# A change to a kernel

A Trainium2 kernel in raw Bass. Each change is traced through the code before it is run; then its result is given, and at the end why.

## The inputs

From the reference program:

~~~python
D_MODEL = 1024
BATCH = 1
SEQ = 256
DEPTH = 1
MEM_LEN = 256
DA_HEADS = 4
DA_QK_DIM = 64
DA_V_DIM = 2 * DA_QK_DIM
DA_QK_WIDTH = DA_HEADS * 2 * DA_QK_DIM
DA_WIDTH = DA_HEADS * DA_V_DIM
Q_BLOCK = 128
HG_HEADS = 4
HG_K = 128
HG_V = 128
HG_WIDTH = HG_HEADS * HG_K
HG_CHUNK = 64
CA_HEADS = 4
CA_DIM = 128
CA_WIDTH = CA_HEADS * CA_DIM
N_BRANCH = 3
IN_WIDTHS = (DA_QK_WIDTH, DA_QK_WIDTH, DA_WIDTH,
             HG_WIDTH, HG_WIDTH, HG_HEADS * HG_V, HG_HEADS * HG_V,
             CA_WIDTH, N_BRANCH * D_MODEL)
IN_TOTAL = sum(IN_WIDTHS)
N_EXPERTS = 16
N_GROUPS = 4
EXPERTS_PER_GROUP = N_EXPERTS // N_GROUPS
TOP_K = 2
D_EXPERT = 512
EPS = 1e-6
kernel_name = "hybrid_diffattn_hgrn2_memxattn_groupmoe"
_drawn_inputs = setup_inputs
def setup_inputs(seed: int = 0) -> dict:
    key = jax.random.key(seed)
    ks = jax.random.split(key, 20)
    f32 = jnp.float32
    D = D_MODEL
    n = lambda k, shape, s: jax.random.normal(k, shape, f32) * s
    return {
        "x": n(ks[0], (BATCH, SEQ, D), 1.0),
        "mem": n(ks[1], (BATCH, MEM_LEN, D), 1.0),
        "g_mix": 1.0 + n(ks[2], (DEPTH, D), 0.02),
        "w_in": n(ks[3], (DEPTH, D, IN_TOTAL), D ** -0.5),
        "da_lambda": n(ks[4], (DEPTH, 4, DA_QK_DIM), 0.1),
        "da_sub_g": 1.0 + n(ks[5], (DEPTH, DA_V_DIM), 0.02),
        "hg_lower_bounds": n(ks[6], (DEPTH, HG_WIDTH), 0.1),
        "hg_out_g": 1.0 + n(ks[7], (DEPTH, HG_V), 0.02),
        "g_mem": 1.0 + n(ks[8], (DEPTH, D), 0.02),
        "w_mem_kv": n(ks[9], (DEPTH, D, 2 * CA_WIDTH), D ** -0.5),
        "w_branch": n(ks[10], (DEPTH, N_BRANCH, DA_WIDTH, D), DA_WIDTH ** -0.5),
        "w_out": n(ks[11], (DEPTH, D, D), 0.5 * D ** -0.5),
        "g_ffn": 1.0 + n(ks[12], (DEPTH, D), 0.02),
        "w_router": n(ks[13], (D, N_EXPERTS), D ** -0.5),
        "router_bias": n(ks[14], (N_EXPERTS,), 0.01),
        "w_exp_gate": n(ks[15], (DEPTH, N_EXPERTS, D, D_EXPERT), D ** -0.5),
        "w_exp_up": n(ks[16], (DEPTH, N_EXPERTS, D, D_EXPERT), D ** -0.5),
        "w_exp_down": n(ks[17], (DEPTH, N_EXPERTS, D_EXPERT, D), 0.5 * D_EXPERT ** -0.5),
        "g_final": 1.0 + n(ks[18], (D,), 0.02),
    }
def setup_inputs(seed=0):
    import zlib
    import numpy as np
    out = dict(_drawn_inputs(seed))
    spreads = {}
    factors = {'da_lambda': 58.724,
     'hg_out_g': 20.341,
     'g_mem': 8.0,
     'g_final': 8.447,
     'da_sub_g': 5.471,
     'g_ffn': 3.359}
    for name, (base, spread) in spreads.items():
        noise = np.random.default_rng([zlib.crc32(name.encode()), seed]).standard_normal(out[name].shape)
        drawn = base * np.exp(spread * noise) if base else spread * noise
        out[name] = __import__('jax').numpy.asarray(drawn.astype(out[name].dtype))
    for name, factor in factors.items():
        out[name] = (out[name] * factor).astype(out[name].dtype)
    return out
~~~

## The kernel

This version passes the check below. Parts that the changes do not touch are left out, as marked.

~~~python
from contextlib import ExitStack
import concourse.bass as bass
from concourse import mybir
ALU = mybir.AluOpType
ACT = mybir.ActivationFunctionType
AX_X = mybir.AxisListType.X
F32 = mybir.dt.float32
F32R = mybir.dt.float32r
I32 = mybir.dt.int32
P = 128
SEQ = 256
TT = SEQ // P
D = 1024
KT = D // P
HEADS = 4
W = 512
WT = W // P
QK = 64
HALF = W
# ... lines 20 to 22 left out
N_EXPERTS = 16
PAIRS = N_EXPERTS // 2
GROUPS = 4
SLOTS = P // 2
ROUNDS = SEQ // SLOTS
SLOT = 4096
RING = 4
# ... lines 30 to 32 left out
IN_BLOCK = {"hg_f": 4, "hg_q": 3, "hg_i": 5, "hg_g": 6, "da_q": 0, "da_k": 1, "da_v": 2,
            "ca_q": 7, "gate_da0": 8, "gate_da1": 9, "gate_hg0": 10, "gate_hg1": 11,
            "gate_ca0": 12, "gate_ca1": 13}
UNITS = ["hg_f", "hg_q", "hg_i", "hg_g", "da_q", "da_k", "da_v", "mv", "mk", "ca_q",
         "gate_hg0", "gate_hg1", "gate_da0", "gate_da1", "gate_ca0", "w_hg", "gate_ca1",
         "w_da", "w_ca", "w_out0", "w_out1"]
NU = len(UNITS)
TURNED = {"hg_f", "hg_q", "da_q", "da_k", "mk", "ca_q"}
BRANCH = {"w_da": 0, "w_hg": 1, "w_ca": 2}
JOBS = []
# ... lines 43 to 50 left out
def side_work(job):
    work = []
# ... lines 53 to 56 left out
    if job in (11, 12):
# ... lines 58 to 66 left out
    if 13 <= job < 13 + HEADS:
        work.append(("ca_o", job - 13))
    if 12 <= job < 12 + HEADS:
        work.append(("ca_t", job - 12))
    if 11 <= job < 11 + HEADS:
# ... lines 72 to 77 stand in the diff
    chunks = [(n, q) for n in range(NJ) for q in range(PARTS[n])]
    done = 0
# ... lines 80 to 92 left out
def build(nc, x_in, mem_in, g_mix, w_in, da_lambda, da_sub_g, lower, out_g, g_mem, w_mem_kv,
          w_branch, w_out, g_ffn, w_router, router_bias, w_gate, w_up, w_down, g_final, out):
    with ExitStack() as ctx:
        def sem(name):
            return ctx.enter_context(nc.semaphore(name))
        bank = [ctx.enter_context(nc.psum_tensor(f"bank{i}", [P, 512], F32)) for i in range(8)]
        KIB = 256
        arena = ctx.enter_context(nc.sbuf_tensor("arena", [P, 207 * KIB + KIB // 2], F32))
        base = nc.sbuf_base - (207 * KIB + KIB // 2) * 4
        def at_(name, kib, *shape, dt=F32):
            return nc.alloc_sbuf_tensor_at(name, [P, *shape], dt, offset=base + int(kib * 1024))
# ... lines 104 to 106 left out
        act_hi = at_("act_hi", 72, KT, SEQ, dt=F32R)
        act_lo = at_("act_lo", 80, KT, SEQ, dt=F32R)
# ... lines 109 to 111 left out
        mem = at_("mem", 140, TT, D)
# ... lines 113 to 125 left out
        gain = at_("gain", 192, D)
# ... lines 127 to 129 left out
        ident = at_("ident", 200.5, P)
# ... lines 131 to 134 left out
        small = at_("small", 205.25, 160)
        wr = at_("wr", 205.875, KT, N_EXPERTS)
        bias_r = at_("bias_r", 206.375, N_EXPERTS)
        lower_t = at_("lower_t", 206.4375, HEADS)
        ints = at_("ints", 206.5, SLOTS, dt=I32)
        lam_in = at_("lam_in", 156, 4, QK)
        normed = at_("normed", 120, TT, D)
        mem_n = at_("mem_n", 128, TT, D)
        q_da = at_("q_da", 132, HEADS, SEQ)
        k_da = at_("k_da", 136, HEADS, SEQ)
        mem_hi = at_("mem_hi", 140, KT, SEQ, dt=F32R)
        mem_lo = at_("mem_lo", 120, KT, SEQ, dt=F32R)
        mk_t = at_("mk_t", 144, HEADS, SEQ)
        q_ca = at_("q_ca", 140, HEADS, SEQ)
        merged = at_("merged", 140, TT, D)
        o_hg = at_("o_hg", 148, TT, HEADS, P)
        p_ca_t = at_("p_ca_t", 170, TT, SEQ)
# ... lines 152 to 164 stand in the diff
        ones = p_da_t[:, P:2 * P]
        slot_no = p_da_t[:, 2 * P:2 * P + SLOTS]
        falling = p_da_t[:, 3 * P - N_EXPERTS:3 * P]
        route = p_da[:, :, :].rearrange("p m s -> p (m s)")
        PAD = N_EXPERTS + 2
        note = route[:, 320:580]
        def route_buf(n, cols=N_EXPERTS):
            return route[:, n * TT * PAD:(n + 1) * TT * PAD].rearrange("p (t e) -> p t e", t=TT)[:, :, 0:cols]
        score, hot, sel, msel, eq, hot1, comb, slot_of = (route_buf(i) for i in range(8))
        comb_p, slot_of_p = route_buf(6, PAD), route_buf(7, PAD)
        ss_x, v_x, y_x, n_x = (small[:, i:i + 2] for i in (0, 2, 4, 6))
        lam_c, nlam_c = small[:, 8:9], small[:, 9:10]
        lam_w = small[:, 10:16]
        mx = small[:, 16:24]
        sm = small[:, 24:32]
        ss_h, v_h, y_h, n_h = (small[:, i:i + 8] for i in (32, 40, 48, 56))
# ... lines 181 to 196 stand in the diff
        dve_step = sem("dve_step")
        act_step = sem("act_step")
        squares_done, normed_ready = sem("squares_done"), sem("normed_ready")
        turned_done, turned_read = sem("turned_done"), sem("turned_read")
        rest_read = sem("rest_read")
# ... lines 202 to 204 left out
        dve_read = sem("dve_read")
# ... lines 206 to 220 left out
        logits_done, logits_exp, hot_ready, rank_done, routed = (
            sem(n) for n in ("logits_done", "logits_exp", "hot_ready", "rank_done", "routed"))
# ... lines 223 to 230 left out
        out_ready, stored = sem("out_ready"), sem("stored")
        silu_ready, shifted = sem("silu_ready"), sem("shifted")
        def bcast(src, *dims):
            return src.partition_broadcast(P)
        def jobs_with(n):
            return 1 + max(i for i, (u, _) in enumerate(JOBS) if u == UNITS[n])
        def expert_slot(m):
# ... lines 238 to 244 stand in the diff
        def chunk_used_by(g):
            n = max(j for j in range(NJ) if sum(PARTS[:j]) <= g)
# ... lines 247 to 249 left out
        def chunk_of(n, q):
            u, half = JOBS[n]
            w = slot[UNITS.index(u) % RING][:, :].rearrange("p (k n) -> p k n", n=D if u in BRANCH else W)
            if u in TURNED:
                return w[:, :, q * P:(q + 1) * P], "p (k n) -> p k n", P
            if u in BRANCH:
                return w[:, 2 * q:2 * q + 2, half * HALF:(half + 1) * HALF], "p (k n) -> p k n", W
            return w[:, 2 * q:2 * q + 2, :], "p (k n) -> p k n", W
        def split_rest(eng, n, q):
            g = chunk_no(n, q)
            src, as_, width = chunk_of(n, q)
            eng.wait_ge(hi_ready, g + 1)
            eng.tensor_tensor(w_lo[g % 4][:, :].rearrange(as_, n=width), src,
                              w_hi[g % 4][:, :].bitcast(F32).rearrange(as_, n=width), ALU.subtract)\
               .then_inc(lo_ready[g % 2], 1)
# ... lines 265 to 267 left out
        def _(sp):
            w_in_v = w_in.rearrange("(k p) (b n) -> p b k n", p=P, n=W)
            w_kv_v = w_mem_kv.rearrange("(k p) (b n) -> p b k n", p=P, n=W)
# ... lines 271 to 279 stand in the diff
                if n >= RING:
                    sp.wait_ge(job_done, jobs_with(n - RING))
                if u in IN_BLOCK:
                    src = w_in_v[:, IN_BLOCK[u]]
                elif u in ("mk", "mv"):
                    src = w_kv_v[:, 0 if u == "mk" else 1]
                elif u in BRANCH:
                    src = w_branch[BRANCH[u]].rearrange("(k p) n -> p k n", p=P)
                else:
                    src = w_out_v[:, int(u[-1])]
                dst = slot[n % RING][:, :].rearrange("p (k n) -> p k n", n=src.shape[-1])
                sp.dma_start(dst, src).then_inc(slot_loaded[n % RING], 16)
            def load_quad(quad, first):
                for m in range(6 * QUAD):
                    pair, kind, e = m // 6, m % 6 // 2, m % 2
                    w = (w_gate, w_up, w_down)[kind]
                    s = expert_slot(m)
                    if isinstance(quad, int) and quad == 0 and m < 8:
                        if m == 0:
                            sp.wait_ge(job_done, jobs_with(UNITS.index("w_hg")))
                            sp.wait_ge(day_done, 2)
                            sp.wait_ge(cao_done, HEADS)
                        elif m < 6:
                            sp.wait_ge(job_done, jobs_with(UNITS.index(
                                {1: "w_da", 2: "w_ca", 4: "w_ca", 3: "w_out0", 0: "w_out1"}[s])))
                    else:
                        sp.wait_ge(unit_done, quad * 24 + (m + 1 - 8))
                    src = w[bass.ds((first + pair) * 2 + e, 1)].rearrange("a (k p) n -> p (a k) n", p=P)
# ... lines 308 to 322 left out
        def _(pool):
            steps = [0]
            def then(ins):
                steps[0] += 1
                ins.then_inc(pool_step, 1)
                pool.wait_ge(pool_step, steps[0])
            then(pool.memset(ident[:, :], 0.0))
            pool.affine_select(out=ident[:, :], in_=ident[:, :], compare_op=ALU.not_equal, fill=1.0, base=0,
                               pattern=[[-1, P]], channel_multiplier=1).then_inc(consts_made, 1)
            then(pool.memset(masks[:, :], 1.0))
            for l, m in enumerate(LEVELS[1:8]):
                v = masks[:, l * 64:(l + 1) * 64].rearrange("p (b j) -> p b j", j=m)
                then(pool.affine_select(out=v, in_=v, compare_op=ALU.is_ge, fill=0.0, base=0,
                                        pattern=[[-2 * m, 64 // m], [0, m]], channel_multiplier=1))
                then(pool.affine_select(out=v, in_=v, compare_op=ALU.is_ge, fill=0.0, base=m - 1,
                                        pattern=[[2 * m, 64 // m], [0, m]], channel_multiplier=-1))
# ... lines 339 to 344 left out
            pool.affine_select(out=distance[:, P:3 * P], in_=distance[:, P:3 * P], compare_op=ALU.is_ge,
                               fill=NEG, base=P, pattern=[[-1, SEQ]], channel_multiplier=1)\
                .then_inc(consts_made, 1)
            for q in (0, 2):
                split_rest(pool, 0, q)
            for what, n, q in ORDER:
# ... lines 351 to 364 stand in the diff
            def then(ins):
# ... lines 366 to 372 stand in the diff
                      (lower_t[:, :], lower.rearrange("l (h p) -> p (l h)", p=P)),
                      (wr[:, :, :], w_router.rearrange("(k p) n -> p k n", p=P))]
            for dst, src in smalls:
                act.dma_start(dst, src, allow_slow_non_contiguous=dst.shape[-1] == HEADS)\
                    .then_inc(small_loaded, 16)
            n_square = [0]
            def squares(src, loaded=None):
                for t in range(TT):
                    if loaded:
                        act.wait_ge(loaded[t], 16)
                    n_square[0] += 1
                    act.activation(tmp[:, :], src[:, t, :], ACT.Square, accum_out=ss_x[:, t:t + 1])\
                        .then_inc(squares_done, 1)
                    act.wait_ge(squares_done, n_square[0])
            def split_chunk(n, q):
# ... lines 388 to 413 stand in the diff
            copies = {"hg_i": v_hg, "da_q": q_da, "da_k": k_da, "da_v": v_da, "mk": mk_t, "mv": mv, "ca_q": q_ca}
            def read_job(n):
                u, _ = JOBS[n]
# ... lines 417 to 425 left out
                elif u in ("hg_q", "hg_g"):
                    if u == "hg_q":
                        act.wait_ge(normed_ready, 4)
# ... lines 429 to 434 left out
                else:
                    if u == "gate_ca1":
                        act.wait_ge(dve_read, 2)
# ... lines 438 to 440 left out
            for what, n, k in ORDER:
                if what == "split":
                    split_chunk(n, k)
                elif what == "read":
                    if n in ACT_JOBS:
                        read_job(n)
                    if JOBS[n][0].startswith("w_out"):
                        half = int(JOBS[n][0][-1])
                        act.wait_ge(dve_read, 7 + half)
                        for t in range(TT):
                            n_square[0] += 1
                            act.activation(tmp[:, 0:W], x[:, t, half * W:(half + 1) * W], ACT.Square,
                                           accum_out=ss_half[:, 2 * half + t:2 * half + t + 1])\
                                .then_inc(squares_done, 1)
                            act.wait_ge(squares_done, n_square[0])
                elif what == "turn_merge":
                    act.wait_ge(dao_done, HEADS)
                    act.dma_start(gain[:, :], bcast(g_ffn[0])).then_inc(gffn_loaded, 16)
                    for b in range(4):
                        round_turned(act_hi, 2 * b, 4 + b, 9 + b)
                elif what == "side":
# ... lines 462 to 468 stand in the diff
                                       ACT.Copy).then_inc(hgy_read, 1)
                    if kind == "da_s":
# ... lines 471 to 479 left out
                    if kind == "da_t":
                        act.wait_ge(dat_done, k + 1)
                        act.activation(p_da_t[:, :], bank[7][:, 0:384], ACT.Copy).then_inc(dat_read, 1)
                    if kind == "da_y":
                        act.wait_ge(day_done, k + 1)
                        act.activation(flat(y_hi[0])[:, k * 512:(k + 1) * 512], bank[4 + 2 * k][:, :],
                                       ACT.Copy).then_inc(day_read, 1)
# ... lines 487 to 495 left out
                    if kind == "ca_t":
                        act.wait_ge(cat_done, k + 1)
                        act.activation(flat(p_ca_t), bank[6][:, :], ACT.Copy).then_inc(cat_read, 1)
# ... lines 499 to 516 stand in the diff
                for c in range(2):
                    act.wait_ge(pick_done, g * 2 + (c + 1))
                    act.activation(picked[:, 4 * c:4 * c + 4, :],
                                   bank[6 + c][:, :].rearrange("p (k s) -> p k s", k=4),
                                   ACT.Copy).then_inc(pick_read, 1)
            def pair(r, p):
                i = r * PAIRS + p
                act.wait_ge(ct_done, i + 1)
                act.activation(hot_t[:, :], bank[4][:, 0:SEQ], ACT.Copy).then_inc(ct_read, 1)
                act.wait_ge(unit_done, i * 6 + 2)
                act.activation(sig[:, :], bank[0][:, :], ACT.Sigmoid).then_inc(gate_sig, 1)
                read_pick(r * (PAIRS + 1) + p + 1)
                act.wait_ge(a_done, i + 1)
                act.activation(a_t[:, :, :], bank[0][:, :].rearrange("p (a s) -> p a s", a=WT),
                               ACT.Copy).then_inc(a_read, 1)
# ... lines 532 to 552 left out
        def _(pe):
            pe.wait_ge(consts_made, 1)
            def turn(src, banks, first):
                last = None
                for b in banks:
                    for k in (2 * (b - first), 2 * (b - first) + 1):
                        for t in range(TT):
                            c = (k % 2) * SEQ + t * P
                            last = pe.transpose(bank[b][:, c:c + P], src[:, t, k * P:(k + 1) * P], ident[:, :])
                    last.then_inc(turned_done, 1)
# ... lines 563 to 706 left out
            def turn_merge():
                pe.wait_ge(day_rest, 2)
                pe.wait_ge(cao_rest, HEADS)
                for b in range(4):
                    if b % 2 == 0:
                        pe.wait_ge(merged_ready, 3 + b // 2)
                    for k in (2 * b, 2 * b + 1):
                        for t in range(TT):
                            c = (k % 2) * SEQ + t * P
# ... lines 716 to 721 stand in the diff
                elif what == "turn_merge":
                    turn_merge()
                elif what == "side":
                    kind = n
# ... lines 726 to 731 stand in the diff
                        hg_o(k)
                    elif kind == "hg_y":
# ... lines 734 to 753 left out
                    elif kind == "ca_s":
                        ca_s(k)
                    elif kind == "ca_t":
# ... lines 757 to 777 stand in the diff
                pe.wait_ge(hots_ready, g + 1)
                if not isinstance(g, int) or g > 0:
# ... lines 780 to 788 stand in the diff
                kn = KT if kind < 2 else WT
                ws = []
                for e in range(2):
                    m = 6 * j + 2 * kind + e
                    s = expert_slot(m)
                    pe.wait_ge(slot_loaded[s], expert_count(quad, m))
# ... lines 795 to 841 left out
            def round_(r):
                pick(r * (PAIRS + 1))
# ... lines 844 to 849 stand in the diff
            with pe.If(many > SLOTS):
                with pe.Fori(1, ROUNDS) as r:
                    round_(r)
        @block.vector
        def _(dve):
            steps = [0]
            def then(ins):
                steps[0] += 1
                ins.then_inc(dve_step, 1)
# ... lines 859 to 897 stand in the diff
            then(dve.tensor_reduce(lam_w[:, 0:2], prod, AX_X, ALU.add))
            dve.tensor_tensor(lb_w[:, 0:4], lower_t[:, :], lower_t[:, :], ALU.subtract).then_inc(lam_ready, 1)
            dve.wait_ge(lam_exp, 2)
            then(dve.tensor_tensor(lam_w[:, 4:5], lam_w[:, 2:3], lam_w[:, 3:4], ALU.subtract))
            then(dve.tensor_scalar(lam_c, lam_w[:, 4:5], LAM_INIT, None, ALU.add))
            then(dve.tensor_scalar(nlam_c, lam_c, -1.0, None, ALU.mult))
            then(dve.reciprocal(lb_w[:, 8:12], lb_w[:, 4:8]))
# ... lines 905 to 911 stand in the diff
                n = HEADS * SEQ // (2 * m)
                whole = source[:, 0:2 * n].rearrange("p (b r) -> p b r", r=2)
                left, right = (whole[:, :, i:i + 1].to_broadcast([P, n, m]) for i in range(2))
# ... lines 915 to 918 left out
            def job_work(n):
                u, half = JOBS[n]
                b = [bank[2 * (n % 2)], bank[2 * (n % 2) + 1]]
                if u in BRANCH:
# ... lines 923 to 925 left out
                    dve.wait_ge(act_read, ACT_JOBS.index(JOBS.index((f"gate_{name}{half}", 0))) + 1)
                    cols = slice(half * HALF, (half + 1) * HALF)
# ... lines 928 to 933 left out
                    last.then_inc(dve_read, 1)
                    dve.wait_ge(dve_read, n - sum(j < n for j in ACT_JOBS) + 1)
                    if name != "hg":
# ... lines 937 to 939 left out
                        dve.wait_ge(merged_ready, 2 * ["da", "ca"].index(name) + half + 1)
# ... lines 941 to 946 left out
                else:
# ... lines 948 to 955 left out
                    elif u == "hg_q":
# ... lines 957 to 960 left out
                        dve.engine_nop().then_inc(hg_ready, 1)
# ... lines 962 to 981 left out
            totals = {1: flat(f_t), 2: tot[:, :], 4: flat(cross), 8: tot[:, :], 16: flat(cross),
                      32: tot[:, :], 64: flat(cross), 128: tot[:, :]}
# ... lines 984 to 990 stand in the diff
                    if m == 0:
                        dve.wait_ge(consts_made, 2)
# ... lines 993 to 1008 left out
                    dve.engine_nop().then_inc(hg_ready, 1)
# ... lines 1010 to 1061 left out
                elif kind == "ca_o":
                    dve.wait_ge(cao_read, k + 1)
                    rest_of_y(2, slice(k * SEQ, (k + 1) * SEQ), bank[7][:, 0:SEQ]).then_inc(cao_rest, 1)
# ... lines 1065 to 1075 left out
            for what, n, k in ORDER:
# ... lines 1077 to 1080 left out
                elif what == "turn_merge":
                    for b in range(4):
                        rest_turned(act_hi, act_lo, 2 * b, 4 + b, 9 + b)
                elif what == "side":
# ... lines 1085 to 1102 stand in the diff
                                   ALU.add))
            sel_g = sel.rearrange("p t (g e) -> p t g e", g=GROUPS)
            duo = note[:, 0:TT * GROUPS * 6].rearrange("p (t g c) -> p t g c", t=TT, g=GROUPS)
# ... lines 1106 to 1121 left out
            dve.tensor_tensor(hot, hot1, eq, ALU.add).then_inc(hot_ready, 1)
            dve.wait_ge(hot_ready, 1)
            then(dve.tensor_tensor(comb, score, hot, ALU.mult))
            both = note[:, 128:130]
            then(dve.tensor_reduce(both, comb, AX_X, ALU.add))
            then(dve.reciprocal(both, both))
# ... lines 1128 to 1136 stand in the diff
            dve.engine_nop().then_inc(scat_read, 1)
            def stage(g, p, picked_before, turned_before):
                shape = [P, TT, 2, SLOTS]
                s_v = hot_s.rearrange("p t (e s) -> p t e s", e=2)
                c_v = hot_c.rearrange("p t (e s) -> p t e s", e=2)
                cols = bass.ds(p * 2, 2)
# ... lines 1143 to 1145 left out
                dve.tensor_tensor(s_v, slot_no.unsqueeze(1).unsqueeze(1).to_broadcast(shape),
                                  slot_of_p[:, :, cols].unsqueeze(3).to_broadcast(shape), ALU.is_equal)\
                    .then_inc(hots_ready, 1)
# ... lines 1149 to 1155 stand in the diff
                g = r * (PAIRS + 1) + p
                stage(g + 1, p + 1, g * 2 + 2, i + 1)
# ... lines 1158 to 1162 left out
                for t in range(TT):
                    for c in range(2):
                        cols = slice(c * 512, (c + 1) * 512)
# ... lines 1166 to 1178 left out
            with dve.If(many > SLOTS):
                with dve.Fori(1, ROUNDS) as r:
                    dve.tensor_scalar(slot_of, slot_of, -float(SLOTS), None, ALU.add).then_inc(shifted, 1)
                    dve.wait_ge(shifted, r)
# ... lines 1183 to 1189 stand in the diff
_LAYER = {"w_in", "w_mem_kv", "w_branch", "w_out", "w_exp_gate", "w_exp_up", "w_exp_down"}
def kernel(**inputs):
# ... lines 1192 to 1207 left out
~~~

## The check

Each version is built for the chip and then run in the instruction-level simulator with its race detector on. The run must end, and the outputs must be finite and agree with the reference within bounds. A version can fail by a data race, a semaphore race, a deadlock, NaN or inf, wrong values, a read of memory that it has not written, or a refusal by the build. The simulator fills memory that was never written with NaN and refuses most reads of bytes that still belong to an earlier tile.

## Change 1, to the kernel above

~~~diff
--- before.py
+++ after.py
@@ -72,6 +72,8 @@
         work.append(("ca_s", job - 11))
     if job == 16:
         work += [("da_y", 0), ("da_y", 1)]
+    if JOBS[job][0] == "w_out0":
+        work += [("x2_t", 0), ("logits", 0)]
     return work
 def schedule():
     order = []
@@ -152,13 +154,15 @@
         y_hi = {b: at_(f"y{b}_hi", kib, HEADS, SEQ, dt=F32R) for b, kib in ((1, 164), (0, 188), (2, 184))}
         y_lo = {b: at_(f"y{b}_lo", kib, HEADS, SEQ, dt=F32R) for b, kib in ((1, 172), (0, 192), (2, 148))}
         x2_t = at_("x2_t", 72, KT, SEQ)
-        xn = at_("xn", 120, TT, D)
+        xg = at_("xg", 140, TT, D)
+        xn_hi = at_("xn_hi", 120, TT, D, dt=F32R)
+        xn_lo = at_("xn_lo", 80, TT, D, dt=F32R)
         picked = at_("picked", 128, KT, P)
         a_t = at_("a_t", 132, WT, P)
         sig = at_("sig", 134, W)
         down_s = at_("down_s", 136, D)
         act_s = at_("act_s", 184, W)
-        hot_s = at_("hot_s", 186, TT, P)
+        hot_s = at_("hot_s", 186, TT, P, dt=F32R)
         hot_c = at_("hot_c", 187, TT, P)
         hot_t = at_("hot_t", 188, SEQ)
         before = p_da_t[:, 0:P]
@@ -181,16 +185,21 @@
         lb_w = small[:, 64:80]
         ss_half = small[:, 80:84]
         warm = small[:, 84:85]
+        nscale = small[:, 86:88]
+        gain_t = [small[:, 112 + 8 * i:120 + 8 * i] for i in range(3)]
         mxc = small[:, 96:104]
         smc = small[:, 104:112]
         slot_loaded = [sem(f"slot{i}_loaded") for i in range(len(slot))]
         x_loaded = [sem(f"x{t}_loaded") for t in range(TT)]
+        first_loaded = [sem(f"first{q}_loaded") for q in range(4)]
         hi_ready = sem("hi_ready")
         lo_ready = [sem("lo_ready_pool"), sem("lo_ready_dve")]
         chunk_used = sem("chunk_used")
-        mem_loaded, gmix_loaded, gmem_loaded, gffn_loaded, gfin_loaded = (
-            sem(n) for n in ("mem_loaded", "gmix_loaded", "gmem_loaded",
-                             "gffn_loaded", "gfin_loaded"))
+        mem_loaded, gains_loaded, gffn_loaded, gfin_loaded = (
+            sem(n) for n in ("mem_loaded", "gains_loaded", "gffn_loaded", "gfin_loaded"))
+        warm_ready = sem("warm_ready")
+        root_ready = sem("root_ready")
+        xg_ready, xn_ready, xn_rest = sem("xg_ready"), sem("xn_ready"), sem("xn_rest")
         small_loaded = sem("small_loaded")
         consts_made = sem("consts_made")
         pool_step = sem("pool_step")
@@ -238,7 +247,7 @@
             return E_SLOTS[m % 8]
         def expert_count(quad, m):
             s = E_SLOTS[m % 8]
-            before_it = sum(n % RING == s for n in range(NU)) if s < RING else 0
+            before_it = sum(n % RING == s for n in range(1, NU)) if s < RING else 0
             return quad * 48 + 16 * (before_it + m // 8 + 1)
         def chunk_no(n, q):
             return sum(PARTS[:n]) + q
@@ -271,9 +280,14 @@
             w_out_v = w_out.rearrange("(k p) (b n) -> p b k n", p=P, n=W)
             for t in range(TT):
                 sp.dma_start(x[:, t, :], x_in[0, t * P:(t + 1) * P, :]).then_inc(x_loaded[t], 16)
+            for q in range(4):
+                part = chunk_of(0, q)[0]
+                sp.dma_start(part, w_in_v[:, IN_BLOCK[UNITS[0]], :, q * P:(q + 1) * P])\
+                    .then_inc(first_loaded[q], 16)
+            sp.wait_ge(small_loaded, 16 * 6)
             for n, u in enumerate(UNITS):
-                if n == 1:
-                    sp.wait_ge(small_loaded, 16 * 6)
+                if n == 0:
+                    continue
                 if n == 2:
                     sp.dma_start(mem[:, :, :], mem_in.rearrange("b (t p) d -> p (b t) d", p=P))\
                         .then_inc(mem_loaded, 16)
@@ -351,14 +365,29 @@
                 if what == "split" and chunk_no(n, q) % 2 == 0:
                     split_rest(pool, n, q)
             pool.wait_ge(dao_done, HEADS)
-            then(pool.iota(ints[:, 0:SLOTS], pattern=[[1, SLOTS]], base=0, channel_multiplier=0))
+            then(pool.iota(ints[:, 0:SLOTS], pattern=[[1, SLOTS]], base=1, channel_multiplier=0))
             then(pool.tensor_copy(slot_no, ints[:, 0:SLOTS]))
             then(pool.iota(ints[:, 0:N_EXPERTS], pattern=[[-1, N_EXPERTS]], base=N_EXPERTS, channel_multiplier=0))
             then(pool.tensor_copy(falling, ints[:, 0:N_EXPERTS]))
             then(pool.memset(ones, 1.0))
             then(pool.affine_select(out=before, in_=ones, compare_op=ALU.is_gt, fill=0.0, base=0,
                                     pattern=[[1, P]], channel_multiplier=-1))
-            pool.memset(route, -1.0).then_inc(consts_made, 1)
+            pool.memset(route, 0.0).then_inc(consts_made, 1)
+            pool.wait_ge(turned_done, 12)
+            pool.wait_ge(gffn_loaded, 16)
+            for half in range(2):
+                cols = slice(half * HALF, (half + 1) * HALF)
+                pool.wait_ge(dve_read, 7 + half)
+                pool.tensor_tensor(xg[:, :, cols], x[:, :, cols],
+                                   gain[:, cols].unsqueeze(1).to_broadcast([P, TT, HALF]), ALU.mult)\
+                    .then_inc(xg_ready, 1)
+            for t in range(TT):
+                pool.wait_ge(xn_ready, t + 1)
+                if t == 0:
+                    pool.wait_ge(xg_ready, 2)
+                then(pool.tensor_scalar(xg[:, t, :], xg[:, t, :], y_x[:, t:t + 1], None, ALU.mult))
+                pool.tensor_tensor(xn_lo[:, t, :], xg[:, t, :], xn_hi[:, t, :].bitcast(F32), ALU.subtract)\
+                    .then_inc(xn_rest, 1)
         @block.scalar
         def _(act):
             steps = [0]
@@ -366,7 +395,11 @@
                 steps[0] += 1
                 ins.then_inc(act_step, 1)
                 act.wait_ge(act_step, steps[0])
-            act.dma_start(gain[:, :], bcast(g_mix[0])).then_inc(gmix_loaded, 16)
+            for dst, g in zip(gain_t, (g_mix, g_mem, g_ffn)):
+                act.dma_start(dst, g.rearrange("l (k p) -> p (l k)", p=P), allow_slow_non_contiguous=True)\
+                    .then_inc(gains_loaded, 16)
+            act.wait_ge(warm_ready, 1)
+            act.activation(warm, warm, ACT.Sigmoid)
             smalls = [(sub_gain[:, :], bcast(da_sub_g[0])), (hg_gain[:, :], bcast(out_g[0])),
                       (bias_r[:, :], bcast(router_bias)),
                       (lam_in[:, :, :], bcast(da_lambda[0])),
@@ -388,26 +421,43 @@
                 g = chunk_no(n, q)
                 src, as_, width = chunk_of(n, q)
                 un = UNITS.index(JOBS[n][0])
-                act.wait_ge(slot_loaded[un % RING], 16 * (un // RING + 1))
+                if n == 0:
+                    act.wait_ge(first_loaded[q], 16)
+                else:
+                    act.wait_ge(slot_loaded[un % RING], 16 * (un // RING + (un % RING > 0)))
                 if g >= 4:
                     act.wait_ge(*chunk_used_by(g - 4))
                 act.activation(w_hi[g % 4][:, :].rearrange(as_, n=width), src, ACT.Copy).then_inc(hi_ready, 1)
-            def round_turned(dst, k0, b, count):
+            def round_turned(dst, k0, b, count, gains=None):
                 act.wait_ge(turned_done, count)
-                act.activation(dst[:, k0:k0 + 2, :], bank[b][:, :].rearrange("p (k s) -> p k s", k=2),
-                               ACT.Copy).then_inc(turned_read, 1)
+                if gains is None:
+                    last = act.activation(dst[:, k0:k0 + 2, :],
+                                          bank[b][:, :].rearrange("p (k s) -> p k s", k=2), ACT.Copy)
+                else:
+                    for k in range(2):
+                        last = act.activation(dst[:, k0 + k, :], bank[b][:, k * SEQ:(k + 1) * SEQ], ACT.Copy,
+                                              scale=gains[:, k0 + k:k0 + k + 1])
+                last.then_inc(turned_read, 1)
+            def norm_tile(src, dst, n):
+                act.wait_ge(root_ready, n)
+                act.activation(dst[:, 0, :], src[:, 0, :], ACT.Copy, scale=y_x[:, 0:1])\
+                    .then_inc(normed_ready, 1)
             squares(x, x_loaded)
-            for q in range(4):
-                split_chunk(0, q)
+            split_chunk(0, 0)
+            norm_tile(x, normed, 1)
+            split_chunk(0, 1)
+            act.wait_ge(gains_loaded, 16 * 3)
             for b in range(4):
-                round_turned(act_hi, 2 * b, b, b + 1)
+                round_turned(act_hi, 2 * b, b, b + 1, gain_t[0])
+            split_chunk(0, 2)
+            split_chunk(0, 3)
             act.wait_ge(lam_ready, 1)
             act.activation(lam_w[:, 2:4], lam_w[:, 0:2], ACT.Exp).then_inc(lam_exp, 1)
             act.activation(lb_w[:, 4:8], lb_w[:, 0:4], ACT.Exp).then_inc(lam_exp, 1)
+            act.wait_ge(mem_loaded, 16)
             act.wait_ge(normed_ready, 2)
-            act.dma_start(gain[:, :], bcast(g_mem[0])).then_inc(gmem_loaded, 16)
-            act.wait_ge(mem_loaded, 16)
             squares(mem)
+            norm_tile(mem, mem_n, 2)
             def halves(dst):
                 return [dst[:, 0:512], dst[:, 512:1024]]
             flat = lambda b: b[:, :, :].rearrange("p a s -> p (a s)")
@@ -462,7 +512,10 @@
                     kind = n
                     if kind == "mem_t":
                         for b in range(4):
-                            round_turned(mem_hi, 2 * b, 4 + b, 5 + b)
+                            round_turned(mem_hi, 2 * b, 4 + b, 5 + b, gain_t[1])
+                    if kind == "x2_t":
+                        for b in range(2):
+                            round_turned(x2_t, 2 * b, 4 + b, 13 + b, gain_t[2])
                     if kind == "hg_y":
                         act.wait_ge(hgy_done, k + 1)
                         act.activation(flat(y_hi[1])[:, k * 512:(k + 1) * 512], bank[4 + 2 * k][:, :],
@@ -499,18 +552,21 @@
                     if kind == "ca_o":
                         act.wait_ge(cao_done, k + 1)
                         act.activation(y_hi[2][:, k, :], bank[7][:, 0:SEQ], ACT.Copy).then_inc(cao_read, 1)
-            act.activation(warm, ss_half[:, 0:1], ACT.Exp, scale=-1.0)
+            act.activation(warm, warm, ACT.Exp)
             for b in range(2):
-                act.wait_ge(turned_done, 13 + 2 * b)
-                act.activation(x2_t[:, 4 * b:4 * b + 2, :],
-                               bank[4 + 2 * b][:, :].rearrange("p (k s) -> p k s", k=2),
-                               ACT.Copy).then_inc(turned_read, 1)
+                round_turned(x2_t, 4 + 2 * b, 6 + b, 15 + b, gain_t[2])
             act.wait_ge(logits_done, 1)
+            act.wait_ge(root_ready, 3)
             act.wait_ge(consts_made, 3)
-            act.activation(score, bank[0][:, 0:TT * N_EXPERTS].rearrange("p (t e) -> p t e", t=TT), ACT.Exp,
-                           scale=-1.0).then_inc(logits_exp, 1)
+            for t in range(TT):
+                act.activation(score[:, t, :], bank[0][:, t * N_EXPERTS:(t + 1) * N_EXPERTS], ACT.Exp,
+                               scale=nscale[:, t:t + 1]).then_inc(logits_exp, 1)
+            act.wait_ge(xg_ready, 2)
+            for t in range(TT):
+                act.activation(xn_hi[:, t, :], xg[:, t, :], ACT.Copy, scale=y_x[:, t:t + 1])\
+                    .then_inc(xn_ready, 1)
             act.dma_start(gain[:, :], bcast(g_final)).then_inc(gfin_loaded, 16)
-            act.wait_ge(logits_exp, 1)
+            act.wait_ge(logits_exp, 2)
             act.sem_inc(a_read, 1)
             act.sem_inc(down_read, 2)
             def read_pick(g):
@@ -716,6 +772,24 @@
                             last = pe.transpose(bank[4 + b][:, c:c + P], merged[:, t, k * P:(k + 1) * P],
                                                 ident[:, :])
                     last.then_inc(turned_done, 1)
+            def turn_x2(half):
+                pe.wait_ge(dve_read, 7 + half)
+                for b in (2 * half, 2 * half + 1):
+                    for k in (2 * b, 2 * b + 1):
+                        for t in range(TT):
+                            c = (k % 2) * SEQ + t * P
+                            last = pe.transpose(bank[4 + b][:, c:c + P], x[:, t, k * P:(k + 1) * P],
+                                                ident[:, :])
+                    last.then_inc(turned_done, 1)
+            def logits(half):
+                pe.wait_ge(turned_read, 14 + 2 * half)
+                for t in range(TT):
+                    for k in range(4 * half, 4 * half + 4):
+                        last = pe.matmul(bank[0][:, t * N_EXPERTS:(t + 1) * N_EXPERTS],
+                                         x2_t[:, k, t * P:(t + 1) * P], wr[:, k, :],
+                                         start=(k == 0), stop=(k == KT - 1))
+                if half == 1:
+                    last.then_inc(logits_done, 1)
             for what, n, k in ORDER:
                 if what == "part":
                     job_part(n, k)
@@ -726,6 +800,10 @@
                     if kind == "mem_t":
                         pe.wait_ge(normed_ready, 4)
                         turn(mem_n, range(4, 8), 4)
+                    elif kind == "x2_t":
+                        turn_x2(0)
+                    elif kind == "logits":
+                        logits(0)
                     elif kind == "hg_p":
                         hg_p(k)
                     elif kind == "hg_o":
@@ -757,21 +835,14 @@
                         ca_t(k)
                     elif kind == "ca_o":
                         ca_o(k)
-            pe.wait_ge(normed_ready, 6)
-            turn(xn, range(4, 8), 4)
-            pe.wait_ge(turned_read, 16)
-            for t in range(TT):
-                for k in range(KT):
-                    last = pe.matmul(bank[0][:, t * N_EXPERTS:(t + 1) * N_EXPERTS],
-                                     x2_t[:, k, t * P:(t + 1) * P], wr[:, k, :],
-                                     start=(k == 0), stop=(k == KT - 1))
-            last.then_inc(logits_done, 1)
+            turn_x2(1)
+            logits(1)
             pe.wait_ge(hot_ready, 1)
             pe.wait_ge(consts_made, 3)
             rk = [bank[1][:, i * N_EXPERTS:(i + 1) * N_EXPERTS] for i in range(3)]
             pe.matmul(rk[0], before, hot[:, 0, :], start=True, stop=True)
             pe.matmul(rk[1], before, hot[:, 1, :], start=True, stop=False)
-            pe.matmul(rk[1], ones, hot[:, 0, :], start=False, stop=True)
+            pe.matmul(rk[1], ones, hot[:, 0, :], start=False, stop=True).then_inc(rank_done, 1)
             pe.matmul(rk[2], ones, hot[:, 0, :], start=True, stop=False)
             pe.matmul(rk[2], ones, hot[:, 1, :], start=False, stop=True).then_inc(rank_done, 1)
             def pick(g):
@@ -780,9 +851,11 @@
                     pe.wait_ge(pick_read, g * 2)
                 for k in range(KT):
                     for t in range(TT):
-                        last = pe.matmul(bank[6 + k // 4][:, (k % 4) * P:(k % 4 + 1) * P],
-                                         xn[:, t, k * P:(k + 1) * P], hot_s[:, t, :],
-                                         start=(t == 0), stop=(t == TT - 1))
+                        dst = bank[6 + k // 4][:, (k % 4) * P:(k % 4 + 1) * P]
+                        pe.matmul(dst, xn_hi[:, t, k * P:(k + 1) * P], hot_s[:, t, :],
+                                  start=(t == 0), stop=False)
+                        last = pe.matmul(dst, xn_lo[:, t, k * P:(k + 1) * P], hot_s[:, t, :],
+                                         start=False, stop=(t == TT - 1))
                     if k % 4 == 3:
                         last.then_inc(pick_done, 1)
             def expert_mm(b, lhs, kind, quad, j, cols=slice(0, W)):
@@ -844,6 +917,7 @@
                 with pe.Fori(0, PAIRS // QUAD) as q:
                     for j in range(QUAD):
                         pair(r, q, j)
+            pe.wait_ge(xn_rest, 2)
             round_(0)
             pe.wait_ge(routed, 1)
             many = pe.value_load(ints[0:1, 0:1])
@@ -859,39 +933,44 @@
                 dve.wait_ge(dve_step, steps[0])
             def flat(b):
                 return b[:, :, :].rearrange("p a s -> p (a s)")
-            def root(ss, v, y, n, width):
+            def root(ss, v, y, n, width, ready=None):
                 then(dve.tensor_scalar(v, ss, 1.0 / width, EPS, ALU.mult, ALU.add))
                 then(dve.tensor_scalar(y.bitcast(I32), v.bitcast(I32), 1, None, ALU.logical_shift_right))
                 then(dve.tensor_scalar(y.bitcast(I32), y.bitcast(I32), -1.0, float(0x5f3759df), ALU.mult,
                                        ALU.add))
-                for _ in range(4):
+                for i in range(3):
                     then(dve.tensor_tensor(n, y, y, ALU.mult))
                     then(dve.scalar_tensor_tensor(n, n, -0.5, v, ALU.mult, ALU.mult))
                     then(dve.scalar_tensor_tensor(y, n, 1.5, y, ALU.add, ALU.mult))
-            def norm(src, dst, n, loaded, ready):
+                if ready is not None:
+                    dve.engine_nop().then_inc(ready, 1)
+            def norm_tile(src, dst, n):
                 dve.wait_ge(squares_done, n)
-                root(ss_x, v_x, y_x, n_x, D)
-                dve.wait_ge(loaded, 16)
-                for t in range(TT):
-                    dve.scalar_tensor_tensor(dst[:, t, :], src[:, t, :], y_x[:, t:t + 1], gain[:, :],
-                                             ALU.mult, ALU.mult).then_inc(ready, 1)
-            def turned(dst, b, count):
-                dve.wait_ge(turned_done, count)
-                k = 2 * (b % 4)
-                dve.tensor_copy(dst[:, k:k + 2, :], bank[b][:, :].rearrange("p (k s) -> p k s", k=2))\
-                    .then_inc(turned_read, 1)
-            def rest_turned(hi, lo, k0, b, count):
+                root(ss_x, v_x, y_x, n_x, D, root_ready)
+                dve.tensor_scalar(dst[:, 1, :], src[:, 1, :], y_x[:, 1:2], None, ALU.mult)\
+                    .then_inc(normed_ready, 1)
+            def rest_turned(hi, lo, k0, b, count, gains=None):
                 dve.wait_ge(turned_read, count)
-                dve.tensor_tensor(lo[:, k0:k0 + 2, :], bank[b][:, :].rearrange("p (k s) -> p k s", k=2),
-                                  hi[:, k0:k0 + 2, :].bitcast(F32), ALU.subtract).then_inc(rest_read, 1)
+                if gains is None:
+                    last = dve.tensor_tensor(lo[:, k0:k0 + 2, :],
+                                             bank[b][:, :].rearrange("p (k s) -> p k s", k=2),
+                                             hi[:, k0:k0 + 2, :].bitcast(F32), ALU.subtract)
+                else:
+                    for k in range(2):
+                        last = dve.scalar_tensor_tensor(lo[:, k0 + k, :], bank[b][:, k * SEQ:(k + 1) * SEQ],
+                                                        gains[:, k0 + k:k0 + k + 1],
+                                                        hi[:, k0 + k, :].bitcast(F32), ALU.mult, ALU.subtract)
+                last.then_inc(rest_read, 1)
             def rest_of_y(branch, cols, src):
                 return dve.tensor_tensor(flat(y_lo[branch])[:, cols], src,
                                          flat(y_hi[branch])[:, cols].bitcast(F32), ALU.subtract)
-            norm(x, normed, 2, gmix_loaded, normed_ready)
-            for q in (1, 3):
-                split_rest(dve, 0, q)
+            dve.memset(warm, 0.0).then_inc(warm_ready, 1)
+            norm_tile(x, normed, 2)
+            split_rest(dve, 0, 1)
+            dve.wait_ge(gains_loaded, 16 * 3)
             for b in range(4):
-                rest_turned(act_hi, act_lo, 2 * b, b, b + 1)
+                rest_turned(act_hi, act_lo, 2 * b, b, b + 1, gain_t[0])
+            split_rest(dve, 0, 3)
             dve.wait_ge(small_loaded, 16 * 6)
             prod = p_da[:, 0, 0:2 * QK].rearrange("p (a q) -> p a q", a=2)
             then(dve.tensor_tensor(prod, lam_in[:, 0:4:2, :], lam_in[:, 1:4:2, :], ALU.mult))
@@ -905,7 +984,8 @@
             then(dve.tensor_tensor(lb_w[:, 12:16], lb_w[:, 4:8], lb_w[:, 8:12], ALU.mult))
             then(dve.tensor_tensor(lb_w[:, 0:4], lb_w[:, 12:16], lb_w[:, 12:16], ALU.subtract))
             then(dve.tensor_scalar(lb_w[:, 4:8], lb_w[:, 0:4], -1.0, 1.0, ALU.mult, ALU.add))
-            norm(mem, mem_n, 4, gmem_loaded, normed_ready)
+            dve.wait_ge(normed_ready, 2)
+            norm_tile(mem, mem_n, 4)
             def pairs(buf, m):
                 return flat(buf).rearrange("p (b r j) -> p b r j", r=2, j=m)
             def double(m, source, target):
@@ -984,7 +1064,7 @@
             def side(kind, k):
                 if kind == "mem_t":
                     for b in range(4):
-                        rest_turned(mem_hi, mem_lo, 2 * b, 4 + b, 5 + b)
+                        rest_turned(mem_hi, mem_lo, 2 * b, 4 + b, 5 + b, gain_t[1])
                 elif kind == "hg_p":
                     m = LEVELS[k]
                     dve.wait_ge(hgp_done, k + 1)
@@ -1085,18 +1165,18 @@
                     side(n, k)
             dve.wait_ge(squares_done, 8)
             then(dve.tensor_tensor(ss_x, ss_half[:, 0:2], ss_half[:, 2:4], ALU.add))
-            norm(x, xn, 8, gffn_loaded, normed_ready)
-            turned(x2_t, 5, 14)
-            turned(x2_t, 7, 16)
+            root(ss_x, v_x, y_x, n_x, D)
+            dve.tensor_scalar(nscale, y_x, -1.0, None, ALU.mult).then_inc(root_ready, 1)
             def first_max(src, width, dst):
                 top = note[:, 128:130]
                 then(dve.tensor_reduce(top, src, AX_X, ALU.max))
-                then(dve.tensor_tensor(dst, src, top.unsqueeze(2).to_broadcast([P, TT, width]), ALU.is_equal))
-                order = falling[:, 0:width].unsqueeze(1).to_broadcast([P, TT, width])
-                then(dve.tensor_tensor(dst, dst, order, ALU.mult))
+                for t in range(TT):
+                    last = dve.scalar_tensor_tensor(dst[:, t, :], src[:, t, :], top[:, t:t + 1],
+                                                    falling[:, 0:width], ALU.is_equal, ALU.mult)
+                then(last)
                 then(dve.tensor_reduce(top, dst, AX_X, ALU.max))
                 then(dve.tensor_tensor(dst, dst, top.unsqueeze(2).to_broadcast([P, TT, width]), ALU.is_equal))
-            dve.wait_ge(logits_exp, 1)
+            dve.wait_ge(logits_exp, 2)
             then(dve.tensor_scalar(score, score, 1.0, None, ALU.add))
             then(dve.reciprocal(score, score))
             then(dve.tensor_tensor(sel, score, bias_r[:, :].unsqueeze(1).to_broadcast([P, TT, N_EXPERTS]),
@@ -1128,9 +1208,8 @@
             then(dve.tensor_tensor(comb, comb, both.unsqueeze(2).to_broadcast([P, TT, N_EXPERTS]), ALU.mult))
             dve.wait_ge(rank_done, 1)
             rank = bank[1][:, 0:TT * N_EXPERTS].rearrange("p (t e) -> p t e", t=TT)
-            then(dve.tensor_scalar(slot_of, rank, 1.0, None, ALU.add))
-            then(dve.tensor_tensor(slot_of, slot_of, hot, ALU.mult))
-            then(dve.tensor_scalar(slot_of, slot_of, -1.0, None, ALU.add))
+            then(dve.scalar_tensor_tensor(slot_of, rank, 1.0, hot, ALU.add, ALU.mult))
+            dve.wait_ge(rank_done, 2)
             then(dve.reduce_max(note[:, 130:131], bank[1][:, 2 * N_EXPERTS:3 * N_EXPERTS], AX_X))
             dve.tensor_copy(ints[:, 0:1], note[:, 130:131]).then_inc(routed, 1)
             dve.engine_nop().then_inc(expert_act, 1)
@@ -1149,7 +1228,7 @@
                 dve.wait_ge(hots_ready, g + 1)
                 if turned_before is not None:
                     dve.wait_ge(ct_done, turned_before)
-                dve.tensor_tensor(c_v, s_v, comb_p[:, :, cols].unsqueeze(3).to_broadcast(shape), ALU.mult)\
+                dve.tensor_tensor(c_v, s_v.bitcast(F32), comb_p[:, :, cols].unsqueeze(3).to_broadcast(shape), ALU.mult)\
                     .then_inc(hotc_ready, 1)
             def pair(r, p):
                 i = r * PAIRS + p
@@ -1183,7 +1262,12 @@
                     round_(r)
             dve.wait_ge(scat_read, 4 * PAIRS + 1)
             dve.engine_nop().then_inc(residual_ready, 1)
-            norm(x, merged, 10, gfin_loaded, out_ready)
+            dve.wait_ge(squares_done, 10)
+            root(ss_x, v_x, y_x, n_x, D)
+            dve.wait_ge(gfin_loaded, 16)
+            for t in range(TT):
+                dve.scalar_tensor_tensor(merged[:, t, :], x[:, t, :], y_x[:, t:t + 1], gain[:, :],
+                                         ALU.mult, ALU.mult).then_inc(out_ready, 1)
 _INS = ["x", "mem", "g_mix", "w_in", "da_lambda", "da_sub_g", "hg_lower_bounds", "hg_out_g", "g_mem",
         "w_mem_kv", "w_branch", "w_out", "g_ffn", "w_router", "router_bias", "w_exp_gate", "w_exp_up",
         "w_exp_down", "g_final"]
~~~

### Trace

1. The hunks, in order.
- `side_work`: adds `x2_t` and `logits` at job `w_out0`.
- Tensors: `xg` at 140, `xn_hi` at 120, `xn_lo` at 80; `hot_s` becomes F32R.
- `small`: `nscale` at 86:88 and `gain_t` at 112:136. New semaphores `first_loaded`, `gains_loaded`, `warm_ready`, `root_ready`, `xg_ready`, `xn_ready`, `xn_rest`.
- `expert_count` skips unit 0.
- SP: unit 0 is loaded in four column parts.
- Pool: iota base 1, `route` filled with 0, and work on `xg` and `xn_lo`.
- ACT: gain loads, the `warm` activation, scaled `round_turned`, `norm_tile`, the `x2_t` side, per-tile `score`, `xn_hi`.
- PE: `turn_x2`, `logits` split into halves in bank 0, an earlier `rank_done`, and a hi/lo `pick` in banks 6 and 7.
- DVE: three root iterations, `norm_tile`, gain-scaled rests, fused `first_max` and `slot_of`, a bitcast in `stage`, and the final norm inline.

2. Unit 0. `part = chunk_of(0, q)[0]` is `[P, 8, 128]` in slot 0, and the source has the same shape. ACT waits `first_loaded[q]` for chunks 0 to 3. Unit 4 waits 16*(1+0)=16 and unit 5 waits 16*(1+1)=32. Slot 0 lost one load, and `range(1, NU)` subtracts the same one in `expert_count`. SP waits for 96 on `small_loaded`, matching six small loads. These counts close.

3. Start-up order. `squares(x)` brings `squares_done` to 2, and DVE's root ends with `engine_nop().then_inc(ready, 1)`. ACT takes `root_ready` 1 and normalizes tile 0; DVE normalizes tile 1. `normed_ready` 2 needs both. Can the mem root overwrite `y_x` too early? DVE waits `normed_ready` 2 first, and ACT's increment is on the reading activation. After mem the count is 4 only when both tiles are done.

Chunk splits: Pool takes lows 0 and 2, after `hi_ready` 1 and 3; DVE takes 1 and 3. ACT rounds turns 1 to 4 between splits 1 and 2, and PE needs only `consts_made` and `normed_ready` for those turns. No cycle appears.

4. `small` is 160 columns. `nscale` 86:88 lies above `warm` 84:85, and `gain_t` 112:136 lies above `smc` ending at 112. `gains_loaded` reaches 48 before ACT and DVE read the gains. `warm` is set by memset before its first read.

5. Gain placement. The gain now enters after the transpose, where it is a per-partition value for each k. Both `scale=gains[:, k0+k:...]` and the DVE rest `bank*gain - hi` use it. The high and low parts sum to the scaled value.

6. `xg` covers 140 to 148, the bytes of `merged`. Pool waits `turned_done` 12, the last merge turn, then `dve_read` 7 and 8 for each half of x. `xn_ready` t+1 orders ACT's read of `xg[:, t]` before Pool's in-place multiply. The `xn_lo` bytes 80 to 88 are `act_lo`; by then `root_ready` 3 follows `squares_done` 8 and both w_out reads. The g_final DMA into `gain` follows ACT's `xg_ready` 2 wait. PE waits `xn_rest` 2 before `round_(0)`. This chain closes.

7. `x2_t` at 72 shares bytes with `act_hi`, and half 0 is written at the `w_out0` side. Whether w_out1's parts come before that side is fixed by schedule lines left out, so no verdict rests on it.

8. The bank for the split logits. There are 21 units and three extra branch halves, hence 24 jobs; w_out0 as job 22 uses banks 0 and 1, and w_out1 as job 23 uses banks 2 and 3. `turn_x2(0)` waits `dve_read` 7, so w_out0's result has left bank 0. Reuse of that bank is safe.

9. Does the partial sum survive? The loop is `for t in range(TT): for k in range(4 * half, 4 * half + 4)` with `start=(k == 0)`.
- `logits(0)`, t=0: k=0 starts columns 0:16; k=1 to 3 add. The group stays open.
- `logits(0)`, t=1: k=0 has start=True on columns 16:32 of the same bank and all four quadrants.

The Trainium skill's PSUM page states that a first_mm matmul clears the written bits over the whole 2 KiB bank and the quadrants written, leaving the data. Columns 0:16 thus keep their data with bits clear. k=1 to 3 add for t=1.
- `logits(1)`, t=0: k=4 has start=False and meets a clear bit in 0:16. It overwrites the k=0..3 sum and sets the bit; k=5 to 7 add.
- `logits(1)`, t=1: no start was issued since, so its bits are set and k=4..7 add correctly.

The score of each of the first 128 tokens therefore comes from only features 512 to 1023. No matmul between the halves restores those columns: `turn_x2(1)` writes banks 6 and 7. The removed code finished all eight k for one t before starting the next.

10. Consequence. `score` for t=0 goes into sigmoid, top-k and combine weights. Half the contraction is missing, so those tokens choose other experts or weights. Every quantity stays finite, and the exponent input is of ordinary size.

11. Ranks. rk[1] now increments `rank_done` to 1, while rk[2] is still to be written to columns 32:48 of bank 1. DVE waits 1 and reads columns 0:32. The bytes are disjoint, but the bank and quadrants are shared, and the PSUM page names a TensorE write with a VectorE read there as a collision. DVE first runs the comb multiply, reduce, reciprocal and second multiply after `hot_ready`, while PE needs only five 16-column matmuls, so overlap in time is unlikely. Nothing in the semaphores forbids it. It is a possible bank conflict.

12. Slots. rank+1 times hot gives 1..n, with 0 for unchosen. The iota from base 1 matches, and the 0 pad matches no slot. After a shift by 64 the chosen values still fit 1..64. The max waits for `rank_done` 2.

13. `pick`: each region starts at t=0 hi, adds lo, then t=1 hi and lo, and stops before the next k. No interleaving occurs. `hot_s` is written as F32R; `xn_hi` and `xn_lo` are F32R too. `first_max` uses a per-partition `top` and stays in SBUF.

14. Weighing. By the PSUM page, the logits overwrite is certain on every schedule, since both starts precede `logits(1)` in PE order. The bank 1 sharing is real but matters only if reported at bank granularity without overlap in time. The forecast is finite, wrong output caused by the cleared written bits of bank 0, with the bank conflict as the second candidate.

Verdict before the run: it gives wrong values (chance of passing: 5 in 100).

### Result

The version failed with a data race.

~~~text
RaceCondition: Single-core race (core 0)
WRITE(x2_t_115) without proper synchronization with prior op READ(act_hi_58) which is PE instruction #1486, but this WRITE is only synchronized with PE instructions through #1484.
Prior Instruction I-3155 :  PE Matmult out=[dt.float32@bank2_set:[[512, 128], [1, 512]]] in=[dt.float32r@w_lo1_65_set:[[1024, 128], [1, 512]], dt.float32r@act_hi_58_set+512:[[2048, 128], [1, 128]]] start_tensor_calc=False stop_tensor_calc=False tile_size=(128, 128) tile_position=(0, 0) 
Current Instruction I-1062 : ACT Activation wait:S[turned_done]>=14 out=[dt.float32@x2_t_115_set+512:[[2048, 128], [1, 256]]] in=[dt.float32@bank5_set:[[512, 128], [1, 256]], 0, dt.float32@small_92_set+130:[[160, 128], [1, 1]], 0] func=ActivationFunctionType.Copy 
Prior Instruction Traceback:
  File 
~~~

## Trying a fix

Step 7 of the trace left this fault open: `x2_t` and `act_hi` both start at 72. ACT's write at +512, behind `turned_done` 14, races PE #1486, which reads `act_hi` at +512 into bank 2, w_out1's bank. Early `x2_t` needs other bytes; step 9's bank 0 loss and step 11's bank 1 sharing are mended too.

~~~diff
--- before.py
+++ after.py
@@ -154,5 +154,5 @@
         y_hi = {b: at_(f"y{b}_hi", kib, HEADS, SEQ, dt=F32R) for b, kib in ((1, 164), (0, 188), (2, 184))}
         y_lo = {b: at_(f"y{b}_lo", kib, HEADS, SEQ, dt=F32R) for b, kib in ((1, 172), (0, 192), (2, 148))}
-        x2_t = at_("x2_t", 72, KT, SEQ)
+        x2_t = at_("x2_t", 128, KT, SEQ)
         xg = at_("xg", 140, TT, D)
         xn_hi = at_("xn_hi", 120, TT, D, dt=F32R)
@@ -560,5 +560,5 @@
             act.wait_ge(consts_made, 3)
             for t in range(TT):
-                act.activation(score[:, t, :], bank[0][:, t * N_EXPERTS:(t + 1) * N_EXPERTS], ACT.Exp,
+                act.activation(score[:, t, :], bank[t][:, 0:N_EXPERTS], ACT.Exp,
                                scale=nscale[:, t:t + 1]).then_inc(logits_exp, 1)
             act.wait_ge(xg_ready, 2)
@@ -786,5 +786,5 @@
                 for t in range(TT):
                     for k in range(4 * half, 4 * half + 4):
-                        last = pe.matmul(bank[0][:, t * N_EXPERTS:(t + 1) * N_EXPERTS],
+                        last = pe.matmul(bank[t][:, 0:N_EXPERTS],
                                          x2_t[:, k, t * P:(t + 1) * P], wr[:, k, :],
                                          start=(k == 0), stop=(k == KT - 1))
@@ -1207,5 +1207,5 @@
             then(dve.reciprocal(both, both))
             then(dve.tensor_tensor(comb, comb, both.unsqueeze(2).to_broadcast([P, TT, N_EXPERTS]), ALU.mult))
-            dve.wait_ge(rank_done, 1)
+            dve.wait_ge(rank_done, 2)
             rank = bank[1][:, 0:TT * N_EXPERTS].rearrange("p (t e) -> p t e", t=TT)
             then(dve.scalar_tensor_tensor(slot_of, rank, 1.0, hot, ALU.add, ALU.mult))
~~~

At 128 to 136 the printed tenants are `mem_n` and `q_da`, used earlier, and `picked`, `a_t` and `sig`, written after the logits. One bank per token tile keeps each sum's written bits, and both banks are free after `dve_read` 7. Waiting for `rank_done` 2 adds no cycle. The main risk is a left-out tensor still live at 128, or another fault that the race hid. A pass is likelier than not. Chance of passing: 77 in 100.

The patched version passed the check.

The pass confirms the four edits together: the `x2_t` race is gone and outputs agree with the reference. It does not test the `bank[t]` or `rank_done` edits alone, and the patched version was not run on a chip. That 128 to 136 is free rested partly on left-out tensors. The patch gives up `slot_of` starting beside `rk[2]`. Turning x after `w_out1`'s matmuls would also end the race, but lose the early half.

## Why change 1 failed

The deciding rule comes from the code and the message: a write to bytes that another engine reads needs a wait covering that engine's last earlier read. `round_turned` waits only for the transposes, which cover no matmul issued after them.

Before the change, PE turned `xn` after all of `ORDER`, behind `normed_ready` 6. That put every `w_out1` matmul ahead of the transposes for which the `x2_t` write waited.

A chip could give wrong values: the Trainium skill's architecture page says engines run in parallel and unsynchronized access to one memory is a real hazard. `w_out1` could multiply scaled x values in place of merged ones. No chip was run.

The trace in hindsight. Step 7 found the shared bytes, then dropped them because `ORDER` is partly left out. The exact placement was indeed unseen, but the hazard could be stated from the print: `side_work` ties `x2_t` to job 22, job 23 still reads `act_hi`, and ACT's only wait, `turned_done`, covers PE work only up to the transposes. Safety required `w_out1`'s reads of each block to precede them, which no printed wait supplies. Step 14 then left this race out of its ranking.

Step 9's arithmetic stands by the PSUM page: t=1's start clears the bits of t=0's unfinished sum. Its numerical effect was not run by itself, since the race came first. The patched version lacks this fault, because `bank[t][:, 0:N_EXPERTS]` gives each sum its own bank.

Step 11's possible bank 1 conflict, also not run by itself, is absent there too: DVE waits for `rank_done` 2 before its first read of bank 1, so `rk[2]` is finished.

To carry over. When work is moved earlier into a buffer that shares bytes with another tensor, find that tensor's last reader on each engine and check that the new write is ordered after it; a wait on one PE instruction covers no PE instruction issued after it.
